# A change to a kernel

A Trainium2 kernel in Tile. Each change is traced through the code before it is run; then its result is given, and at the end why.

## The inputs

From the reference program:

~~~python
D_MODEL = 1024
BATCH = 1
SEQ = 256
DEPTH = 2
D_ATTN = D_MODEL // 2
N_ATTN_HEADS = 8
HEAD_DIM = D_ATTN // N_ATTN_HEADS
N_KV = 2
HEADS_PER_KV = N_ATTN_HEADS // N_KV
D_REC = D_MODEL - D_ATTN
N_REC_BLOCKS = 8
REC_BW = D_REC // N_REC_BLOCKS
L_CMP = 32
STRIDE = 16
L_SLC = 64
N_SEL = 16
N_LOCAL = 2
W_WIN = 512
CMP_HID = 2 * HEAD_DIM
NSA_QB = 64
R_CMP = L_CMP // STRIDE
R_SLC = L_SLC // STRIDE
N_GATES = 3
CONV_W = 4
C_LRU = 8.0
D_FF = 2816
N_EXPERTS = 8
TOP_K = 2
D_FF_EXPERT = 3584
MOE_BLOCK = 256
N_DENSE = (DEPTH + 1) // 2
N_MOE = DEPTH // 2
PLE_DIM = 256
RMS_EPS = 1e-6
NEG_INF = -1e30
KV_W = N_KV * HEAD_DIM
IN_SPLITS = (D_ATTN, KV_W, KV_W, KV_W, KV_W, KV_W, KV_W, N_ATTN_HEADS * N_GATES, D_REC, D_REC)
IN_COLS = sum(IN_SPLITS)
kernel_name = 'hybrid_nsa_rglru_moe_ple'
~~~

The reference program's inputs, by name, type and shape:

~~~text
x: float32 [1, 256, 1024]
p: float32 [2, 1, 256, 256]
attn_norm: float32 [2, 1024]
w_in: float32 [2, 1024, 2328]
cmp_pos: float32 [2, 2, 32, 64]
cmp_w1: float32 [2, 2, 2048, 128]
cmp_w2: float32 [2, 2, 128, 64]
conv_w: float32 [2, 4, 512]
conv_b: float32 [2, 512]
lru_wa: float32 [2, 8, 64, 64]
lru_ba: float32 [2, 512]
lru_wx: float32 [2, 8, 64, 64]
lru_bx: float32 [2, 512]
lru_lambda: float32 [2, 512]
out_norm_attn: float32 [2, 512]
out_norm_rec: float32 [2, 512]
w_out: float32 [2, 1024, 1024]
ffn_norm: float32 [2, 1024]
dense_w_gate: float32 [1, 1024, 2816]
dense_w_up: float32 [1, 1024, 2816]
dense_w_down: float32 [1, 2816, 1024]
router_w: float32 [1, 1024, 8]
moe_w_gate: float32 [1, 8, 1024, 3584]
moe_w_up: float32 [1, 8, 1024, 3584]
moe_w_down: float32 [1, 8, 3584, 1024]
ple_norm: float32 [2, 1024]
ple_w_gate: float32 [2, 1024, 1024]
ple_w_proj: float32 [2, 256, 1024]
final_norm: float32 [1024]
~~~

## The kernel

This version passes the check below. Parts that the changes do not touch are left out, as marked.

~~~python
import itertools
from contextlib import ExitStack
import concourse.bass as bass
import concourse.tile as tile
from concourse import mybir
from concourse.bass import ds
from concourse._compat import with_exitstack
F32 = mybir.dt.float32
F32R = mybir.dt.float32r
I32 = mybir.dt.int32
U32 = mybir.dt.uint32
AF = mybir.ActivationFunctionType
ALU = mybir.AluOpType
AX = mybir.AxisListType
PSUM = bass.MemoryType.PSUM
P = 128
T = 256
NB = 2
# ... lines 19 to 21 left out
H = 8
# ... lines 23 to 25 left out
D_FFE = 3584
NE = 8
PLE = 256
EPS = 1e-6
NEG = -1e30
SLOT = 2048
HALF = 1024
NRAW = 7
NSPL = 5
NRAW2 = 3
NRG = 10
NT2 = 7
# ... lines 38 to 46 stand in the diff
def decoder_trunk(ctx, tc, x, p, attn_norm, w_in, cmp_pos, cmp_w1, cmp_w2, conv_w, conv_b, lru_wa, lru_ba,
                  lru_wx, lru_bx, lru_lambda, out_norm_attn, out_norm_rec, w_out, ffn_norm, dense_w_gate,
                  dense_w_up, dense_w_down, router_w, moe_w_gate, moe_w_up, moe_w_down, ple_norm, ple_w_gate,
                  ple_w_proj, final_norm, out, stop=None):
    nc = tc.nc
    const = ctx.enter_context(tc.tile_pool(name="const", bufs=1))
    ring = ctx.enter_context(tc.tile_pool(name="ring", bufs=NSPL))
    small = ctx.enter_context(tc.tile_pool(name="small", bufs=4))
    psum = ctx.enter_context(tc.tile_pool(name="psum", bufs=8, space=PSUM))
    cnt = [0]
    def uid(s):
        cnt[0] += 1
        return f"{s}_{cnt[0]}"
    def pst(s="ps"):
        return psum.tile([P, 512], F32, name=uid(s), tag="ps")
    def sm(shape, s, dt=F32, tag=None, bufs=4):
        return small.tile(shape, dt, name=uid(s), tag=tag or s, bufs=bufs)
    pieces = []
    order = {}
    def blocks(q):
        w = 512 if WIDE[q] else 1024
        return [(c, min(w, D_FFE - c)) for c in range(0, D_FFE, w)]
    def piece(key, srcs, kc, n, split="k"):
        pieces.append((key, srcs, kc, n, split))
    def cols(w, c0, c1, k0=0, k1=KC):
        return w[k0 * P:k1 * P, c0:c1].rearrange("(k p) n -> p k n", p=P)
    for i in range(DEPTH):
        w = w_in[i]
        def two(nm, hf):
            c0 = {"xr": 1304, "yg": 1816}[nm] + hf * 256
            piece((i, nm, hf), [(slice(0, 256), None, cols(w, c0, c0 + 256))], KC, 256, "c")
# ... lines 78 to 97 left out
        for hf in range(2):
            c0 = hf * 512
            sr = []
            for g in range(2):
                sr.append((slice(0, 512), g, wo[g * 256:g * 256 + 256, c0:c0 + 512].rearrange(
# ... lines 103 to 116 left out
        else:
            def src(w, q, r0, r1, c0, c1):
                def get():
                    v = w[0, ds(order[q], 1)] if q else w[0, 0:1]
                    return [(slice(0, c1 - c0), None,
                             v[:, r0 * P:r1 * P, c0:c1].rearrange("e (k p) n -> p (e k) n", p=P))]
                return get
            def dn(q, j, n):
                for a in range(n // 256):
                    r0 = j + 2 * a
                    piece((q, "eD", j, a), src(moe_w_down, q, r0, r0 + 2, 0, 1024), 2, 1024,
                          "k" if WIDE[q] else None)
            prev = None
            for q in range(NE):
                for c0, n in blocks(q):
                    if (q, c0) == PP_AT:
                        pp()
                    for nm, ww in (("eG", moe_w_gate), ("eU", moe_w_up)):
                        kc = min(4, 2048 // n)
                        for a in range(KC // kc):
                            piece((q, nm, c0 // P, a), src(ww, q, kc * a, kc * a + kc, c0, c0 + n), kc, n,
                                  "k" if WIDE[q] else None)
                    if prev is not None:
                        dn(*prev)
                    prev = q, c0 // P, n
            dn(*prev)
        for hf in range(2):
            for a in range(2):
                piece((i, "pg", hf, a), [(slice(0, 512), None,
                                          cols(ple_w_gate[i], hf * 512, hf * 512 + 512, 4 * a, 4 * a + 4))], 4, 512)
    keys = {pc[0]: n for n, pc in enumerate(pieces)}
    loaded, ready = {}, {}
    nload, nsplit = [0], [0]
    done = [None, None]
    slots = [None]
    pin_loads = [False]
    def emit_load(upto):
        while nload[0] <= min(upto, len(pieces) - 1):
# ... lines 155 to 163 stand in the diff
            rv = raw[:, :kc * n].rearrange("p (k n) -> p k n", n=n)
            for sl, g, ap in (srcs() if callable(srcs) else srcs):
                dst = rv if g is None else rv[g * 64:(g + 1) * 64]
                r = nc.sync.dma_start(dst[:, :, sl], ap)
                if pin_loads[0]:
                    tc.keep_in_program_order(r)
            loaded[key] = raw, rv
    def emit_split(upto):
        while nsplit[0] <= min(upto, len(pieces) - 1):
            key, srcs, kc, n, split = pieces[nsplit[0]]
            emit_load(nsplit[0])
            nsplit[0] += 1
            raw, rv = loaded.pop(key)
            if split is None:
                ready[key] = rv
# ... lines 179 to 186 stand in the diff
                    src = raw.rearrange("p (k c d) -> p k c d", c=2, d=64)[:, :, m]
                    ho, lw = [v.rearrange("p (k d) -> p k d", d=64) for v in (hi, lo)]
                else:
                    src = rv[:, m * k2:(m + 1) * k2] if split == "k" else rv[:, :, m * n2:(m + 1) * n2]
                    ho, lw = hv, lv
                if key[1] == "pg":
                    for k in range(k2):
                        row = 80 + 8 * key[0] + 4 * key[3] + m * k2 + k
                        gc = par[:, row:row + 1]
                        done[0] = nc.scalar.activation(ho[:, k], src[:, k], AF.Copy, scale=gc)
                        done[1] = nc.vector.scalar_tensor_tensor(lw[:, k], src[:, k], gc, f32(ho[:, k]), op0=ALU.mult,
                                                                 op1=ALU.subtract)
                else:
                    done[0] = nc.scalar.activation(ho, src, AF.Copy)
                    done[1] = nc.vector.tensor_tensor(lw, src, f32(ho), op=ALU.subtract)
                out2.append((hv, lv))
            ready[key] = out2
    depth = [1]
    def use(*key, ahead=None):
        emit_split(keys[key] + (depth[0] if ahead is None else ahead))
        return ready.pop(key)
    pinned = [False]
    def MM(*args, **kw):
        r = nc.tensor.matmul(*args, **kw)
        if pinned[0]:
            pinned[0] = False
            tc.keep_in_program_order(r)
        return r
    def pin_pe():
        pinned[0] = True
    def mm3(o, a, b, first, last):
        if len(a) == 1:
            MM(o, lhsT=a[0], rhs=b[0], start=first, stop=last, skip_group_check=True)
            return
        MM(o, lhsT=a[0], rhs=b[0], start=first, stop=False, skip_group_check=True)
        MM(o, lhsT=a[0], rhs=b[1], start=False, stop=False, skip_group_check=True)
        MM(o, lhsT=a[1], rhs=b[0], start=False, stop=last, skip_group_check=True)
    xt = const.tile([P, NB, D], F32)
    gpool = ctx.enter_context(tc.tile_pool(name="gpool", bufs=1))
    def gain(v, pin=False):
        g = gpool.tile([P, D], F32, name=uid("gain"), tag="gain")
        r = nc.gpsimd.dma_start(g, bass.AP(tensor=v.tensor, offset=v.offset, ap=[[0, P], [1, D]]))
        if pin:
            tc.keep_in_program_order(r)
        return [g[:, :512], g[:, 512:]]
    for b in range(NB):
        for hf in range(2):
            nc.sync.dma_start(xt[:, b, hf * 512:hf * 512 + 512], x[0, b * P:(b + 1) * P, hf * 512:hf * 512 + 512])
        if b == 0:
            grow = gpool.tile([P, D], F32, name="grow", tag="gain")
            nc.scalar.dma_start(grow[0:1, :], attn_norm[0:1, :])
            emit_load(0)
    emit_load(1)
    ones = const.tile([P, P], F32)
    nc.gpsimd.memset(ones, 1.0)
    gain0 = []
    for hf in range(2):
        gain0.append(pst("gain"))
        nc.tensor.matmul(gain0[hf], lhsT=ones[0:1, :], rhs=grow[0:1, hf * 512:hf * 512 + 512], start=True, stop=True)
# ... lines 246 to 248 left out
    nc.vector.tensor_scalar(ident, jp, 0.0, None, op0=ALU.is_equal)
    tri = const.tile([P, P], F32)
    nc.vector.tensor_scalar(tri, jp, 0.0, None, op0=ALU.is_gt)
    mhalf = const.tile([P, 1], F32)
    nc.gpsimd.memset(mhalf, -0.5)
    iot = const.tile([P, P + 1], F32)
    nc.gpsimd.iota(iot, pattern=[[1, P + 1]], base=0, channel_multiplier=0, allow_small_or_imprecise_dtypes=True)
# ... lines 256 to 270 left out
    def load_consts():
        emit_load(2)
# ... lines 273 to 275 left out
        emit_load(3)
# ... lines 277 to 282 left out
        emit_load(5)
# ... lines 284 to 287 left out
    bpool = ctx.enter_context(tc.tile_pool(name="bpool", bufs=1))
    bias = bpool.tile([P, H, T], F32, name="bias", tag="bias")
# ... lines 290 to 293 left out
    def lambda_consts():
        lam = par[:, 56:64].rearrange("p (i c) -> p i c", i=2)
        la = sm([P, DEPTH, 4], "la")
        nc.vector.scalar_tensor_tensor(la, lam, -1.0, lam, op0=ALU.mult, op1=ALU.min)
        le = sm([P, DEPTH, 4], "le")
        nc.scalar.activation(le, la, AF.Exp)
        ld = sm([P, DEPTH, 4], "ld")
        nc.vector.tensor_scalar(ld, le, 2.0, None, op0=ALU.add)
        nc.vector.reciprocal(ld, ld)
        lz = sm([P, DEPTH, 4], "lz")
        nc.vector.tensor_tensor(lz, le, ld, op=ALU.mult)
        lz2 = sm([P, DEPTH, 4], "lz2")
        nc.vector.tensor_tensor(lz2, lz, lz, op=ALU.mult)
        acc = sm([P, DEPTH, 4], "lacc")
        nc.vector.tensor_scalar(acc, lz2, 1.0 / 17, None, op0=ALU.mult)
        for m in range(7, 0, -1):
            nc.vector.scalar_tensor_tensor(acc, acc, 1.0 / (2 * m + 1), lz2, op0=ALU.add, op1=ALU.mult)
        nc.vector.scalar_tensor_tensor(acc, acc, 1.0, lz, op0=ALU.add, op1=ALU.mult)
        lm = sm([P, DEPTH, 4], "lm")
        nc.vector.tensor_scalar(lm, lam, -1.0, 0.0, op0=ALU.mult, op1=ALU.max)
        nc.vector.scalar_tensor_tensor(lm, acc, 2.0, lm, op0=ALU.mult, op1=ALU.add)
        nc.vector.tensor_scalar(clam, lm, -4.0, None, op0=ALU.mult)
    def mask_consts(wk):
        nc.vector.tensor_tensor(rws, rws, par[:, 96:104, None].to_broadcast([P, KC, NE]), op=ALU.mult)
# ... lines 318 to 320 left out
        nc.vector.tensor_scalar(mk, dk, 0.0, -NEG, op0=ALU.is_gt, op1=ALU.mult)
        for h in range(H):
            nc.vector.scalar_tensor_tensor(bias[:, h], dk, -2.0 ** -(h + 1), mk, op0=ALU.mult, op1=ALU.add)
        dc = sm([P, NB, 16], "dc", bufs=1)
# ... lines 325 to 327 left out
        mc = sm([P, NB, 16], "mc", bufs=1)
        nc.vector.tensor_scalar(mc, dc, 0.0, -NEG, op0=ALU.is_lt, op1=ALU.mult)
        for h in range(H):
            nc.vector.scalar_tensor_tensor(cbias[:, :, h], dc, 2.0 ** -(h + 1), mc, op0=ALU.mult, op1=ALU.add)
        dv = sm([P, 4, 2], "dv", bufs=1)
        nc.gpsimd.iota(dv, pattern=[[-16, 4], [-64, 2]], base=0, channel_multiplier=1,
                       allow_small_or_imprecise_dtypes=True)
        dv2 = sm([P, 4, 2], "dv2", bufs=1)
# ... lines 336 to 339 left out
        nc.vector.tensor_scalar(dup, dup, 0.0, None, op0=ALU.is_equal)
    hpool = ctx.enter_context(tc.tile_pool(name="hpool", bufs=1))
    xpool = ctx.enter_context(tc.tile_pool(name="xpool", bufs=2))
    hT = [None, None]
    class Norm:
        def __init__(self, v, g=None):
            self.g = g or gain(v)
# ... lines 347 to 350 left out
        def part(self, b, cs, junk=None):
            ss = sm([P, 1], "ss", bufs=6)
            nc.scalar.activation(self.x[b][:, cs] if junk is None else junk, xt[:, b, cs], AF.Square, accum_out=ss)
            v = sm([P, 1], "rv", bufs=6)
            nc.vector.tensor_scalar(v, ss, 1.0 / D, self.v.get(b, EPS), op0=ALU.mult, op1=ALU.add)
# ... lines 356 to 358 left out
        def rstd(self, b):
            r = sm([P, 1], "rr")
# ... lines 361 to 369 left out
        def tr(self, b, pool=None, tag="hT"):
            if self.hT is None:
                self.hT = [(pool or hpool).tile([P, KC, T], F32R, name=uid("hT"), tag=f"{tag}{m}") for m in range(2)]
                hT[:] = self.hT
            for hf in range(2):
# ... lines 375 to 379 left out
                oh, ol = [v[:, 4 * hf:4 * hf + 4, b * P:(b + 1) * P] for v in self.hT]
                ia = nc.scalar.activation(oh, pv, AF.Copy)
                iv = nc.vector.tensor_tensor(ol, pv, f32(oh), op=ALU.subtract)
            return ia, iv
    class GateNorm:
# ... lines 385 to 388 left out
        def half(self, b, hf, junk):
            ss = sm([P, 1], "ss", bufs=6)
            nc.scalar.activation(junk, xt[:, b, hf * 512:hf * 512 + 512], AF.Square, accum_out=ss)
            v = sm([P, 1], "rv", bufs=6)
            nc.vector.tensor_scalar(v, ss, 4.0 / D, self.v.get(b, 4.0 * EPS), op0=ALU.mult, op1=ALU.add)
            self.v[b] = v
            if hf:
                self.r[b] = sm([P, 1], "rr")
                nc.gpsimd.tensor_tensor(self.r[b], v, mhalf, op=ALU.pow)
        def tr(self, b, hf):
# ... lines 399 to 403 left out
            oh, ol = [v[:, 4 * hf:4 * hf + 4, b * P:(b + 1) * P] for v in self.hT]
            nc.scalar.activation(oh, pv, AF.Copy)
            nc.vector.tensor_tensor(ol, pv, f32(oh), op=ALU.subtract)
    def proj_t(w):
        ps = pst()
# ... lines 409 to 418 left out
    class PleProj:
# ... lines 420 to 423 left out
        def transpose(self):
# ... lines 425 to 432 left out
            nc.vector.tensor_tensor(self.t[1], pv, f32(self.t[0]), op=ALU.subtract)
# ... lines 434 to 443 left out
    def mixers(i, wk, norm, nxt):
# ... lines 445 to 453 left out
        wk.tile([P, 1], F32, name=uid("rg"), tag="rg", bufs=NRG)
# ... lines 455 to 491 left out
        def rg_gates(hf, xc):
            o = []
            for v in range(2):
                ps = pst()
                g = rgt("ri")
                for c in range(2):
# ... lines 498 to 500 left out
                    nc.scalar.activation(g[:, c, :T], ps[:, c * T:(c + 1) * T], AF.Tanh, scale=0.5,
                                         bias=hba[:, n:n + 1])
# ... lines 503 to 552 left out
        ps = proj_t(use(i, "kcvc"))
# ... lines 554 to 580 left out
        ps = proj_t(use(i, "k"))
# ... lines 582 to 592 left out
        ps = pst()
# ... lines 594 to 598 left out
        ps = pst()
# ... lines 600 to 619 left out
        def scores(c):
# ... lines 621 to 630 left out
            nm = sm([P, NB, 2, 2], "nm")
            s = sm([P, NB, 2, 2], "sums")
            ev = [(b, g, r, e1[g][:, r] if b else e0[:, g, r]) for b in (1, 0) for g in range(2) for r in range(2)]
            for b, g, r, v in ev:
                n = T if b else P
                nc.vector.tensor_tensor_reduce(
                    out=v, in0=(s1 if b else s0)[g][:, r * n:(r + 1) * n], in1=bias[:, 4 * g + c, T - n:], scale=1.0,
                    scalar=3e38, op0=ALU.add, op1=ALU.min, accum_out=nm[:, b, g, r:r + 1])
            for b, g, r, v in ev:
                nc.scalar.activation(v, v, AF.Exp, scale=-1.0, bias=nm[:, b, g, r:r + 1],
# ... lines 641 to 648 left out
        def attend(c, e0, e1):
# ... lines 650 to 654 left out
            for n in range(3):
# ... lines 656 to 658 left out
                dst = rgt("pt", (512,))
                if n == 1:
                    nc.vector.tensor_copy(dst, ps)
                else:
                    nc.scalar.activation(dst, ps, AF.Copy)
                pt += [dst[:, m * P:(m + 1) * P] for m in range(4)]
            ps = pst()
            for qb in range(NB):
                qc = slice(qb * P, qb * P + P)
                for r in range(2):
                    for jb in range(qb + 1):
                        for g in range(2):
                            lh = vt[:, jb, r * P + g * 64:r * P + g * 64 + 64]
                            MM(ps[g * 64:g * 64 + 64, qc], lhsT=lh, rhs=pt[(2 * g + r) * 3 + qb + jb],
                               start=(r == 0 and jb == 0), stop=False, skip_group_check=True)
                MM(ps[:, qc], lhsT=vcb[:, 2 * c:2 * c + 2].rearrange("p a b -> p (a b)"), rhs=pct[:, qc], start=False,
                   stop=True, skip_group_check=True)
            nc.scalar.activation(att_h[:, c], ps[:, :T], AF.Copy, scale=prm(72, c))
            nc.vector.scalar_tensor_tensor(att_l[:, c], ps[:, :T], prm(72, c), f32(att_h[:, c]), op0=ALU.mult,
                                           op1=ALU.subtract)
            if c == 0:
                nc.scalar.activation(asq, ps[:, :T], AF.Square)
            else:
                sq = wk.tile([P, T], F32, name=uid("asq"), tag="asq2", bufs=2)
                nc.scalar.activation(sq, ps[:, :T], AF.Square)
                nc.gpsimd.tensor_tensor(asq, asq, sq, op=ALU.add)
        p0 = scores(0)
        q_proj(1)
        cps = pst()
        for c in range(4):
            for b in range(NB):
                o = (c * 2 + b) * 32
                MM(cps[:, o:o + 32], lhsT=qt[:, c, b * P:(b + 1) * P], rhs=kcb.rearrange("p g k -> p (g k)"),
                   start=True, stop=True)
        pc = wk.tile([P, NB, H, 16], F32, name=uid("pc"), tag="pc", bufs=1)
        for g in range(2):
            nc.vector.tensor_tensor(pc[:, :, 4 * g:4 * g + 4, :],
                                    cps[:, :256].rearrange("p (c b g k) -> p g b c k", c=4, b=2, g=2)[:, g],
                                    cbias[:, :, 4 * g:4 * g + 4, :], op=ALU.add)
        cm = sm([P, NB, H], "cm")
        nc.vector.tensor_reduce(cm, pc, axis=AX.X, op=ALU.min)
        bc = lambda v: v[:, :, :, None].to_broadcast([P, NB, H, 16])
        nc.vector.tensor_tensor(pc, pc, bc(cm), op=ALU.subtract)
        nc.scalar.activation(pc, pc, AF.Exp, scale=-1.0)
        nc.vector.tensor_tensor(pc, pc, cmask[:, :, None, :].to_broadcast([P, NB, H, 16]), op=ALU.mult)
        cs = sm([P, NB, H], "cs")
        nc.vector.tensor_reduce(cs, pc, axis=AX.X, op=ALU.add)
# ... lines 706 to 716 left out
        w = use(i, "wor", 0, ahead=0)
        wor(0, w, 0)
        ps = pst()
# ... lines 720 to 726 left out
        w = use(i, "wor", 1, ahead=0)
# ... lines 728 to 732 left out
        w = [use(i, "woa", hf, ahead=0) for hf in range(2)]
# ... lines 734 to 756 left out
        def logits(b, hf):
            for k in range(4):
                MM(lg[b][:, :NE], lhsT=xts[b][:, 4 * hf + k], rhs=rws[:, 4 * hf + k], start=(hf + k == 0),
# ... lines 760 to 796 left out
    def dense(i, wk, norm):
# ... lines 798 to 805 left out
        def down(j, ah, al, blocks=(0, 1), w=None, cs=(0, 1)):
            w = w or use(i, "D", j)
            for b in blocks:
                for c in cs:
                    for hf in range(2):
                        mm3(acc[b][hf], (ah[:, c, b * P:(b + 1) * P], al[:, c, b * P:(b + 1) * P]),
                            [v[:, 0, hf * 512:hf * 512 + 512] for v in w[c]], j == 0 and c == 0,
                            j == NJ - 1 and c == 1)
        pend = []
        for j in range(NJ):
# ... lines 816 to 818 left out
            nc.scalar.activation(sl, pg, AF.Silu)
# ... lines 820 to 823 left out
            nc.vector.tensor_tensor(al, sl, f32(ah), op=ALU.subtract)
            if pend and j < NJ - 1:
                down(*pend.pop())
            pend.append((j, ah.rearrange("p (c t) -> p c t", c=2), al.rearrange("p (c t) -> p c t", c=2)))
        nrm = GateNorm(wk, "phT")
        ws = [use(i, "D", v[0], ahead=0) for v in pend]
        for b in range(NB):
            down(*pend[0], (b,), ws[0])
            if b:
                nrm.tr(0, 0)
                down(*pend[1], (b,), ws[1], (0,))
                nrm.tr(0, 1)
                down(*pend[1], (b,), ws[1], (1,))
            else:
                down(*pend[1], (b,), ws[1])
            for hf in range(2):
                xs = xt[:, b, hf * 512:hf * 512 + 512]
                nc.vector.tensor_tensor(xs, xs, acc[b][hf], op=ALU.add)
                nrm.half(b, hf, acc[b][hf])
        return pp.o, nrm
    def moe(i, wk, norm):
# ... lines 845 to 853 left out
        for n in range(2):
            nc.vector.tensor_tensor(one[n], iot[:, None, :NE].to_broadcast([P, NB, NE]),
                                    fi[:, :, n:n + 1].to_broadcast([P, NB, NE]), op=ALU.is_equal)
        mem = wk.tile([P, NB, NE], F32, name="mem")
        nc.vector.tensor_tensor(mem, one[0], one[1], op=ALU.add)
        ps = pst()
        MM(ps[:, :2 * NE], lhsT=tri, rhs=mem.rearrange("p b e -> p (b e)"), start=True, stop=False,
           skip_group_check=True)
        MM(ps[:, NE:2 * NE], lhsT=ones, rhs=mem[:, 0], start=False, stop=True, skip_group_check=True)
        e2 = wk.tile([P, NB, 1], F32, name="e2")
        for b in range(NB):
            nc.vector.tensor_scalar(e2[:, b], m8[:, b, 1:2], m8[:, b, 0:1], norm.r[b], op0=ALU.subtract, op1=ALU.mult)
        marks = {}
        marks["e"] = nc.scalar.activation(e2, e2, AF.Exp)
        gk = wk.tile([P, NB, 2], F32, name="gk")
        nc.vector.tensor_scalar(gk[:, :, 0:1], e2, 1.0, None, op0=ALU.add)
        nc.vector.reciprocal(gk[:, :, 0:1], gk[:, :, 0:1])
        nc.vector.tensor_tensor(gk[:, :, 1:2], gk[:, :, 0:1], e2, op=ALU.mult)
        gm = wk.tile([P, NB, NE], F32, name="gm")
        for n in range(2):
            nc.vector.tensor_tensor(one[n], one[n], gk[:, :, n:n + 1].to_broadcast([P, NB, NE]), op=ALU.mult)
        marks["g"] = nc.vector.tensor_tensor(gm, one[0], one[1], op=ALU.add)
        rk = wk.tile([P, NB, NE], F32, name="rk")
# ... lines 877 to 921 stand in the diff
                marks["v"] = nc.vector.tensor_scalar(oh[:, b], iota, rcol[b], None, op0=ALU.is_equal)
            xh = wk.tile([P, KC, P], F32R if split else F32, name=uid("xh"), tag="xh", bufs=1)
            xl = wk.tile([P, KC, P], F32R, name=uid("xl"), tag="xl", bufs=1) if split else None
            for a in range(2):
                ps = pst()
                for k in range(4):
                    kk = 4 * a + k
                    for b in range(NB):
                        MM(ps[:, k * P:(k + 1) * P], lhsT=h[b][:, kk * P:(kk + 1) * P], rhs=oh[:, b], start=(b == 0),
                           stop=(b == 1))
                o = xh[:, 4 * a:4 * a + 4].rearrange("p k t -> p (k t)")
                marks["a"] = nc.scalar.activation(o, ps, AF.Copy)
                if split:
                    nc.vector.tensor_tensor(xl[:, 4 * a:4 * a + 4].rearrange("p k t -> p (k t)"), ps, f32(o),
                                            op=ALU.subtract)
            return oh, (xh, xl) if split else (xh,)
        def turn(oh):
            ps = pst()
            for b in range(NB):
                nc.tensor.transpose(ps[:, b * P:(b + 1) * P], oh[:, b], ident)
# ... lines 942 to 944 left out
        def y_split(y):
            yh, yl = [wk.tile([P, 512], F32R, name=uid("ys"), tag="t2", bufs=NT2) for _ in range(2)]
            nc.scalar.activation(yh, y, AF.Copy)
            nc.vector.tensor_tensor(yl, y, f32(yh), op=ALU.subtract)
            return yh, yl
        def scatter(sc, gcol, y, b, hf):
            ps = pst()
            for m in range(2):
                MM(ps, lhsT=sc[:, b * P:(b + 1) * P], rhs=y[m], start=(m == 0), stop=(m == 1))
            xs = xt[:, b, hf * 512:hf * 512 + 512]
            nc.vector.scalar_tensor_tensor(xs, ps, gcol[b], xs, op0=ALU.mult, op1=ALU.add)
            return ps
        def scatter_all(sc, gcol, ys):
            for b in range(NB):
                for hf in range(2):
                    scatter(sc, gcol, ys[hf], b, hf)
        def act_t(pg, pu):
            sl = wk.tile([P, 512], F32, name=uid("sl"), tag="t2", bufs=NT2)
            nc.scalar.activation(sl, pg, AF.Silu)
            marks["m"] = nc.vector.tensor_tensor(sl, sl, pu, op=ALU.mult)
            return sl
        def act_split(sl, split):
# ... lines 967 to 974 left out
            nc.vector.tensor_tensor(al, ps, f32(ah), op=ALU.subtract)
# ... lines 976 to 981 left out
        def up(e, nm, j, xg, getw):
            ps = pst("gu")
            for a in range(2):
                w = getw(e, nm, 4 * j, a)
# ... lines 986 to 989 left out
        def down_part(e, j, y, av, w, c, hf):
            mm3(y[hf], [v[:, c * P:(c + 1) * P] for v in av], wcol(w, c % 2, hf), j == 0 and c == 0,
                j == NJ - 1 and c == 3)
        def down(e, j, y, av, getw):
            for a in range(2):
                w = getw(e, "eD", 4 * j, a)
                for c in (2 * a, 2 * a + 1):
                    for hf in range(2):
                        down_part(e, j, y, av, w, c, hf)
        col = lambda t, e: [t[:, b, e:e + 1] for b in range(NB)]
        def over():
            n_over = nc.values_load(novs[0:1, 0:1], min_val=0, max_val=NE - 1)
            with tc.For_i(0, n_over, 1) as n:
                over_one(n)
        def over_one(n):
            sel = wk.tile([P, NE], F32, name="sel")
            nc.vector.scalar_tensor_tensor(sel, ovs, iot[:, ds(n + 1, 1)], ov, op0=ALU.is_equal, op1=ALU.mult)
            jk = wk.tile([P, NB, NE], F32, name="jk")
            rg2 = wk.tile([P, 2, NB], F32, name="rg2")
            for m, src in enumerate((rk, gm)):
                nc.vector.tensor_tensor(jk, src, sel[:, None, :].to_broadcast([P, NB, NE]), op=ALU.mult)
                nc.vector.tensor_reduce(rg2[:, m], jk, axis=AX.X, op=ALU.add)
            ef = wk.tile([P, 1], F32, name="ef")
            nc.vector.tensor_tensor(jk[:, 0], room, sel, op=ALU.mult)
            nc.vector.tensor_reduce(ef, jk[:, 0], axis=AX.X, op=ALU.add)
            nc.vector.tensor_scalar(rg2[:, 0], rg2[:, 0], ef, 64.0, op0=ALU.subtract, op1=ALU.subtract)
            nc.vector.tensor_tensor(jk[:, 0], iot[:, :NE], sel, op=ALU.mult)
            nc.vector.tensor_reduce(ef, jk[:, 0], axis=AX.X, op=ALU.add)
            ei = wk.tile([P, 1], I32, name="ei")
            nc.vector.tensor_copy(ei, ef)
            ev = nc.sync.value_load(ei[0:1, 0:1], min_val=0, max_val=NE - 1)
            oh, xg = gather([rg2[:, 0, b:b + 1] for b in range(NB)], iot[:, 1:], False)
            sc = turn(oh)
            def getw(e, nm, j, a):
                parts = []
                for m in range(4):
                    raw = wk.tile([P, 512], F32, name=uid("raw"), tag="t2", bufs=NT2)
                    if nm == "eD":
                        r0 = j * P + a * 256 + m // 2 * 128
                        src = moe_w_down[0, ds(ev, 1), r0:r0 + 128, m % 2 * 512:m % 2 * 512 + 512]
                    else:
                        r0 = a * 512 + m * 128
                        src = (moe_w_gate if nm == "eG" else moe_w_up)[0, ds(ev, 1), r0:r0 + 128,
                                                                      j * P:j * P + 512]
                    nc.sync.dma_start(raw, src.rearrange("e p n -> p (e n)"))
# ... lines 1035 to 1037 left out
            for j in range(NJ):
                pg = up(0, "eG", j, xg, getw)
                pu = up(0, "eU", j, xg, getw)
                down(0, j, y, act_split(act_t(pg, pu), False), getw)
            scatter_all(sc, [rg2[:, 1, b:b + 1] for b in range(NB)], [y_split(v) for v in y])
        halves = [slice(0, 64), slice(64, 128)]
        def gather64(rcol):
            oh = wk.tile([P, NB, P], F32, name=uid("oh"), tag="oh", bufs=1)
            for b in range(NB):
                nc.vector.tensor_scalar(oh[:, b], iot64.rearrange("p a b -> p (a b)"), rcol[b], None,
                                        op0=ALU.is_equal)
            x64 = wk.tile([P, KC, 64], F32, name=uid("x64"), tag="x64", bufs=1)
            ps = pst()
            for kk in range(KC):
                for b in range(NB):
                    MM(ps[:, kk * 64:kk * 64 + 64], lhsT=h[b][:, kk * P:(kk + 1) * P], rhs=oh[:, b, :64],
                       start=(b == 0), stop=(b == 1))
            nc.scalar.activation(x64.rearrange("p k t -> p (k t)"), ps, AF.Copy)
            return oh, x64
        def up64(q, nm, c0, n, x64):
            ps = pst("gu")
            kc, nh = min(4, 2048 // n), n // 2
            for a in range(KC // kc):
                w = use(q, nm, c0 // P, a)
                for k in range(kc):
                    kk = kc * a + k
                    for g, pr in enumerate(halves):
                        MM(ps[pr, :nh], lhsT=x64[:, kk], rhs=w[:, k, g * nh:(g + 1) * nh], start=(kk == 0),
                           stop=(kk == 7), skip_group_check=True)
            return ps
        def act64(pg, pu, n):
            nh = n // 2
            sl = wk.tile([P, 512], F32, name=uid("sl"), tag="t2", bufs=NT2)
            nc.scalar.activation(sl[:, :nh], pg[:, :nh], AF.Silu)
# ... lines 1072 to 1078 left out
            at = wk.tile([P, 512], F32, name=uid("at"), tag="t2", bufs=NT2)
            nc.scalar.activation(at[:, :nh], ps[:, :nh], AF.Copy)
            return at
        def down64(q, c0, n, y, at):
            nt = n // 256
            for a in range(nt):
                w = use(q, "eD", c0 // P, a)
                for m in range(2):
                    hf, c = divmod(2 * a + m, nt)
                    for g, pr in enumerate(halves):
                        MM(y[0][pr], lhsT=at[:, c * P + hf * 64:c * P + hf * 64 + 64],
                           rhs=w[:, m, g * 512:(g + 1) * 512], start=(c0 + a + m == 0),
                           stop=(c0 + n == D_FFE and 2 * a + m == 2 * nt - 1), skip_group_check=True)
        def turn_oh64(oh):
            ps = pst()
            for b in range(NB):
                nc.tensor.transpose(ps[:, b * P:(b + 1) * P], oh[:, b], ident)
# ... lines 1096 to 1098 left out
        def y_copy(y):
            ys = wk.tile([P, 512], F32, name=uid("ys"), tag="t2", bufs=NT2)
            nc.scalar.activation(ys[:, :256], y[:, :256], AF.Copy)
            nc.vector.tensor_copy(ys[:, 256:], y[:, 256:])
            return ys
        def scatter64(sc, gcol, ys, b):
            ps = [pst() for _ in range(2)]
            for hf, pr in enumerate(halves):
                MM(ps[hf], lhsT=sc[pr, b * P:(b + 1) * P], rhs=ys[pr], start=True, stop=True)
            for hf in range(2):
                xs = xt[:, b, hf * 512:hf * 512 + 512]
                nc.vector.scalar_tensor_tensor(xs, ps[hf], gcol[b], xs, op0=ALU.mult, op1=ALU.add)
# ... lines 1111 to 1119 stand in the diff
            def turn(self):
                self.sc = turn(self.oh) if self.wide else turn_oh64(self.oh)
            def up(self, nm, n):
                if self.wide:
                    return up(self.q, nm, n, self.x, use)
                return up64(self.q, nm, *self.blocks[n], self.x)
            def act(self, pg, pu, n):
                return act_t(pg, pu) if self.wide else act64(pg, pu, self.blocks[n][1])
            def split(self, sl, n):
                return act_split(sl, True) if self.wide else turn64(sl, self.blocks[n][1])
            def down(self, n, av):
                if not self.y:
                    self.y = [pst("y") for _ in range(2 if self.wide else 1)]
                if self.wide:
                    down(self.q, n, self.y, av, use)
                else:
                    down64(self.q, *self.blocks[n], self.y, av)
            def copy_y(self):
                self.ys = [(y_split if self.wide else y_copy)(v) for v in self.y]
            def scatter(self):
                if self.wide:
                    scatter_all(self.sc, self.gcol, self.ys)
# ... lines 1142 to 1167 stand in the diff
                    pp.transpose()
                    pp.load()
                pg = x.up("eG", n)
                while late:
                    late.pop().scatter()
                pu = x.up("eU", n)
                if q == PP_AT[0] and n < 4:
                    pp.step(n // 2, n % 2)
# ... lines 1176 to 1184 stand in the diff
                if pend is not None:
                    px, pn, av = pend
                    px.down(pn, av)
                    if n == 0:
                        px.copy_y()
                        late.append(px)
                if x.wide:
                    with tc.issue_after(done[0].ins), tc.issue_after(done[1].ins):
                        pend = x, n, x.split(sl, n)
                else:
                    pend = x, n, x.split(sl, n)
        depth[0] = 0
        x, n, av = pend
        norm = GateNorm(hpool, "hT")
        x.down(n, av)
        emit_split(keys[(i, "pg", 0, 0)])
        x.copy_y()
        junk = [scatter64(x.sc, x.gcol, x.ys[0], 0)]
        norm.tr(0, 0)
        junk.append(scatter64(x.sc, x.gcol, x.ys[0], 1))
# ... lines 1205 to 1207 left out
        return pp.o, norm, fg
    def ple(i, wk, ppj, prev, norm, last):
        tag, bufs = ("t2", NT2) if last else ("sl", 2)
        ph = prev.hT
        owed = {(0, 2): (0, 1), (0, 4): (1, 0), (0, 6): (1, 1)}
        for hf in range(2):
            w = [use(i, "pg", hf, a, ahead=0) for a in range(2)]
            for b in range(NB):
                if not hf and b and not last:
                    prev.tr(b, 0)
                    prev.tr(b, 1)
                parts = 2 if last and hf and b else 1
                n = 512 // parts
                for q in range(parts):
                    ps = pst()
                    for kk in range(KC):
                        if hf and b and kk == 6 and not last:
                            norm.tr(0)
                        if not hf and last and (b, kk) in owed:
                            prev.tr(*owed[(b, kk)])
                        mm3(ps[:, :n], (ph[0][:, kk, b * P:(b + 1) * P], ph[1][:, kk, b * P:(b + 1) * P]),
                            [v[:, kk % 2, q * n:q * n + n] for v in w[kk // 4][kk % 4 // 2]], kk == 0, kk == 7)
                    c0 = hf * 512 + q * n
                    cs = slice(c0, c0 + n)
                    sl = wk.tile([P, 512], F32, name=uid("sl"), tag=tag, bufs=bufs)
                    nc.scalar.activation(sl[:, :n], ps[:, :n], AF.Tanh, scale=prev.r[b])
                    nc.vector.scalar_tensor_tensor(sl[:, :n], sl[:, :n], 1.0, ppj[:, b, cs], op0=ALU.add,
                                                   op1=ALU.mult)
                    xs = xt[:, b, cs]
                    nc.vector.tensor_tensor(xs, xs, sl[:, :n], op=ALU.add)
# ... lines 1238 to 1254 left out
        for hf in range(2):
            norm.half(b, hf)
        norm.scale(b)
        if b == 0:
            norm.tr(b)
    for i in range(DEPTH):
        with tc.tile_pool(name=f"att{i}", bufs=1, reuse_waits="tile") as wk:
            norm = mixers(i, wk, norm, ffn_norm[i])
        if stop == f"mix{i}":
            return dump()
        with tc.tile_pool(name=f"ffn{i}", bufs=1, reuse_waits="tile") as wk:
            if i == 0:
# ... lines 1267 to 1273 stand in the diff
                return dump()
            last = i == DEPTH - 1
            norm = Norm(None, fg) if last else Norm(attn_norm[i + 1])
            ple(i, wk, ppj, prev, norm, last)
        if stop == f"ple{i}":
            return dump()
_INS = ['x', 'p', 'attn_norm', 'w_in', 'cmp_pos', 'cmp_w1', 'cmp_w2', 'conv_w', 'conv_b', 'lru_wa', 'lru_ba',
        'lru_wx', 'lru_bx', 'lru_lambda', 'out_norm_attn', 'out_norm_rec', 'w_out', 'ffn_norm', 'dense_w_gate',
        'dense_w_up', 'dense_w_down', 'router_w', 'moe_w_gate', 'moe_w_up', 'moe_w_down', 'ple_norm',
        'ple_w_gate', 'ple_w_proj', 'final_norm']
_OUTS = [((1, 256, 1024), 'float32')]
def kernel(**inputs):
# ... lines 1286 to 1292 left out
    for name in _INS:
        a = _np.ascontiguousarray(inputs[name])
        arrays[f"in_{name}_dram"] = a
        args.append(nc.dram_tensor(f"in_{name}_dram", a.shape, _mybir.dt.from_np(a.dtype), kind="ExternalInput").ap())
    for i, (shape, dtype) in enumerate(_OUTS):
        dt = _mybir.dt.from_np(_np.dtype(dtype))
        args.append(nc.dram_tensor(f"out_{i}_dram", shape, dt, kind="ExternalOutput").ap())
# ... lines 1300 to 1303 left out
~~~

## The check

Each version is built for the chip and then run in the instruction-level simulator with its race detector on. The run must end, and the outputs must be finite and agree with the reference within bounds. A version can fail by a data race, a semaphore race, a deadlock, NaN or inf, wrong values, a read of memory that it has not written, or a refusal by the build. The simulator fills memory that was never written with NaN and refuses most reads of bytes that still belong to an earlier tile. Tile gives a tile its slot at its first write; tiles of one tag take their slots in the order in which the code first writes them, while other ready work may be reordered; a deadlock over slots is found when the kernel is built.

## Change 1, to the kernel above

~~~diff
--- before.py
+++ after.py
@@ -38,9 +38,11 @@
 NPRE = 12
 MOE_AHEAD = 1
 PP_AT = (6, 0)
-WIDE = (True, False, True, False, True, False, False, False)
-RANK = (2, 0, 3, 1, 4, 5, 6)
+WIDE = (False, True, False, True, False, False, False, False)
+RANK = (0, 2, 1, 3, 4, 5, 6)
 NWIDE = 2
+OVER_AT = 5
+OVER_LOADS = 12
 def f32(ap):
     return ap.bitcast(F32)
 @with_exitstack
@@ -155,9 +157,13 @@
             key, srcs, kc, n, split = pieces[nload[0]]
             nload[0] += 1
             if slots[0] is not None and len(key) == 4 and key[1][0] == "e":
-                pool, tag, bufs = next(slots[0])
-                if tag == "bias" and key[:3:2] >= PP_AT:
+                q = key[0]
+                hl_free = not WIDE[q] and not (key[1] == "eD" and q < NE - 1 and WIDE[q + 1] and
+                                               key[2] == blocks(q)[-1][0] // P)
+                while True:
                     pool, tag, bufs = next(slots[0])
+                    if not (tag == "bias" and key[:3:2] >= PP_AT or tag == "hl" and not hl_free):
+                        break
             else:
                 pool, tag, bufs = ring, "raw", NRAW
             raw = pool.tile([P, SLOT], F32, name=uid("raw"), tag=tag, bufs=bufs)
@@ -179,8 +185,8 @@
                 continue
             out2 = []
             for m in range(2):
-                hi = ring.tile([P, HALF], F32R, name=uid("hi"), tag="hi", bufs=NSPL)
-                lo = ring.tile([P, HALF], F32R, name=uid("lo"), tag="lo", bufs=NSPL)
+                hl = ring.tile([P, 2, HALF], F32R, name=uid("hl"), tag="hl", bufs=NSPL)
+                hi, lo = hl[:, 0], hl[:, 1]
                 k2, n2 = (kc // 2, n) if split == "k" else (kc, n // 2)
                 hv, lv = [v[:, :k2 * n2].rearrange("p (k n) -> p k n", n=n2) for v in (hi, lo)]
                 if split == "q":
@@ -877,45 +883,39 @@
         with tc.issue_after(marks["g"].ins):
             nc.vector.scalar_tensor_tensor(rk, ps[:, :2 * NE].rearrange("p (b e) -> p b e", b=NB), 1.0, mem,
                                            op0=ALU.add, op1=ALU.mult)
-        ps = pst()
-        MM(ps[:, :NE], lhsT=ones, rhs=mem[:, 0], start=True, stop=False)
-        MM(ps[:, :NE], lhsT=ones, rhs=mem[:, 1], start=False, stop=True)
-        cnt = wk.tile([P, NE], F32, name="cnt")
-        nc.vector.tensor_copy(cnt, ps[:, :NE])
+        cps = pst()
+        MM(cps[:, :NE], lhsT=ones, rhs=mem[:, 0], start=True, stop=False)
+        MM(cps[:, :NE], lhsT=ones, rhs=mem[:, 1], start=False, stop=True)
         N7 = NE - 1
-        b7 = lambda v: v.to_broadcast([P, N7, N7])
-        ct = wk.tile([P, NE], F32, name="ct")
-        nc.vector.scalar_tensor_tensor(ct, iot[:, :NE], -1.0 / 16, cnt, op0=ALU.mult, op1=ALU.add)
-        j7 = wk.tile([P, N7, N7], F32, name="j7")
-        nc.vector.tensor_tensor(j7, b7(ct[:, None, 1:]), b7(ct[:, 1:, None]), op=ALU.is_gt)
-        rank = wk.tile([P, N7], F32, name="rank")
-        nc.vector.tensor_reduce(rank, j7, axis=AX.X, op=ALU.add)
-        s7 = wk.tile([P, N7, N7], F32, name="s7")
-        nc.vector.tensor_tensor(s7, b7(iot[:, :N7, None]), b7(rank[:, None, :]), op=ALU.is_equal)
-        nc.vector.tensor_tensor(j7, s7, b7(iot[:, None, 1:NE]), op=ALU.mult)
-        place = wk.tile([P, N7], F32, name="place")
-        nc.vector.tensor_reduce(place, j7, axis=AX.X, op=ALU.add)
-        placei = wk.tile([P, N7], I32, name="placei")
-        nc.vector.tensor_copy(placei, place)
-        room = wk.tile([P, NE], F32, name="room")
-        nc.gpsimd.memset(room[:, 0:1], 64.0 if WIDE[0] else 0.0)
-        nc.vector.tensor_scalar(room[:, 1:], rank, NWIDE - 0.5, 64.0, op0=ALU.is_lt, op1=ALU.mult)
-        ov = wk.tile([P, NE], F32, name="ov")
-        nc.vector.tensor_tensor(ov, cnt, room, op=ALU.subtract)
-        nc.vector.tensor_scalar(ov, ov, 64.0, None, op0=ALU.is_gt)
-        ovs = wk.tile([P, NE], F32, name="ovs")
-        nc.vector.tensor_tensor_scan(ovs, ones[:, :NE], ov, 0.0, op0=ALU.mult, op1=ALU.add)
-        novs = wk.tile([P, 1], I32, name="novs")
-        nc.vector.tensor_copy(novs, ovs[:, NE - 1:NE])
-        rks, gms = [wk.tile([P, NB, NE], F32, name=nm) for nm in ("rks", "gms")]
-        for src, dst in ((rk, rks), (gm, gms)):
-            nc.vector.tensor_copy(dst[:, :, 0:1], src[:, :, 0:1])
-            for b in range(NB):
-                nc.vector.tensor_tensor(j7, s7, b7(src[:, b, None, 1:]), op=ALU.mult)
-                nc.vector.tensor_reduce(dst[:, b, 1:], j7, axis=AX.X, op=ALU.add)
-        iot64 = wk.tile([P, 2, 64], F32, name="iot64")
+        rt = lambda s, shape, dt=F32: wk.tile([P] + list(shape), dt, name=s)
+        cnt, ct, room, ov, ovs = [rt(s, (NE,)) for s in ("cnt", "ct", "room", "ov", "ovs")]
+        rank, place = [rt(s, (N7,)) for s in ("rank", "place")]
+        j7, s7 = [rt(s, (N7, N7)) for s in ("j7", "s7")]
+        placei, novs = rt("placei", (N7,), I32), rt("novs", (1,), I32)
+        rks, gms = [rt(s, (NB, N7)) for s in ("rks", "gms")]
+        iot64 = rt("iot64", (2, 64))
         for n in range(2):
-            nc.vector.tensor_copy(iot64[:, n], iot[:, 1:65])
+            nc.gpsimd.tensor_copy(iot64[:, n], iot[:, 1:65])
+        nc.gpsimd.memset(room[:, 0:1], 0.0)
+        def ranks():
+            b7 = lambda v: v.to_broadcast([P, N7, N7])
+            nc.vector.tensor_copy(cnt, cps[:, :NE])
+            nc.vector.scalar_tensor_tensor(ct, iot[:, :NE], -1.0 / 16, cnt, op0=ALU.mult, op1=ALU.add)
+            nc.vector.tensor_tensor(j7, b7(ct[:, None, 1:]), b7(ct[:, 1:, None]), op=ALU.is_gt)
+            nc.vector.tensor_reduce(rank, j7, axis=AX.X, op=ALU.add)
+            nc.vector.tensor_tensor(s7, b7(iot[:, :N7, None]), b7(rank[:, None, :]), op=ALU.is_equal)
+            nc.vector.tensor_tensor(j7, s7, b7(iot[:, None, 1:NE]), op=ALU.mult)
+            nc.vector.tensor_reduce(place, j7, axis=AX.X, op=ALU.add)
+            nc.vector.tensor_copy(placei, place)
+            for src, dst in ((rk, rks), (gm, gms)):
+                for b in range(NB):
+                    nc.vector.tensor_tensor(j7, s7, b7(src[:, b, None, 1:]), op=ALU.mult)
+                    nc.vector.tensor_reduce(dst[:, b], j7, axis=AX.X, op=ALU.add)
+            nc.vector.tensor_scalar(room[:, 1:], rank, NWIDE - 0.5, 64.0, op0=ALU.is_lt, op1=ALU.mult)
+            nc.vector.tensor_tensor(ov, cnt, room, op=ALU.subtract)
+            nc.vector.tensor_scalar(ov, ov, 64.0, None, op0=ALU.is_gt)
+            nc.vector.tensor_tensor_scan(ovs, ones[:, :NE], ov, 0.0, op0=ALU.mult, op1=ALU.add)
+            nc.vector.tensor_copy(novs, ovs[:, NE - 1:NE])
         def gather(rcol, iota, split=True):
             oh = wk.tile([P, NB, P], F32, name=uid("oh"), tag="oh", bufs=1)
             for b in range(NB):
@@ -1111,9 +1111,9 @@
             return ps
         class Expert:
             def __init__(self, q):
-                r = RANK[q - 1] + 1 if q else 0
                 self.q, self.wide, self.blocks = q, WIDE[q], blocks(q)
-                self.rcol, self.gcol = col(rks, r), col(gms, r)
+                self.rcol, self.gcol = [col(v[1], RANK[q - 1]) if q else col(v[0], 0)
+                                        for v in ((rk, rks), (gm, gms))]
                 self.y = []
             def gather(self):
                 self.oh, self.x = gather(self.rcol, iot[:, 1:]) if self.wide else gather64(self.rcol)
@@ -1142,26 +1142,23 @@
                 else:
                     for b in range(NB):
                         scatter64(self.sc, self.gcol, self.ys[0], b)
-        if "nofb" not in (stop or ""):
-            pin_loads[0] = True
-            emit_load(keys[(0, "eG", 0, 0)] + NPRE)
-            over()
-            pin_loads[0] = False
+        emit_load(keys[(0, "eG", 0, 0)] + NPRE)
+        ex = [Expert(q) for q in range(NE)]
+        ex[0].gather()
+        marks["d"] = nc.scalar.activation(sm([P, 1], "ahead"), ex[0].oh[:, 0, 0:1], AF.Silu)
+        ranks()
         for q in range(1, NE):
             order[q] = nc.sync.value_load(placei[0:1, RANK[q - 1]:RANK[q - 1] + 1], min_val=1, max_val=NE - 1)
-        depth[0] = 0
+        fg = gain(final_norm, True)
         pend = None
         late = []
-        ex = [Expert(q) for q in range(NE)]
-        ex[0].gather()
-        fg = gain(final_norm, True)
-        marks["d"] = nc.scalar.activation(sm([P, 1], "ahead"), ex[0].oh[:, 0, 0:1], AF.Silu)
-        with tc.issue_after(marks["v"].ins), tc.issue_after(marks["e"].ins):
-            emit_split(keys[(0, "eG", 0, 0)])
-        with tc.issue_after(marks["v"].ins), tc.issue_after(marks["d"].ins):
-            emit_split(keys[(0, "eG", 0, 1)])
         for x in ex:
             q = x.q
+            if q == OVER_AT:
+                pin_loads[0] = True
+                emit_load(keys[(q, "eG", 0, 0)] + OVER_LOADS)
+                over()
+                pin_loads[0] = False
             for n in range(len(x.blocks)):
                 if (q, x.blocks[n][0]) == PP_AT:
                     pp = PleProj(i, wk, "t2", NT2, bpool, "bias")
@@ -1176,9 +1173,6 @@
                 sl = x.act(pg, pu, n)
                 if q + n == 0:
                     x.turn()
-                    depth[0] = MOE_AHEAD
-                    with tc.issue_after(marks["m"].ins):
-                        emit_split(keys[(0, "eG", 4, 0)])
                 if n == len(x.blocks) - 1 and q < NE - 1:
                     ex[q + 1].gather()
                     ex[q + 1].turn()
@@ -1267,7 +1261,7 @@
                 ppj, prev = dense(i, wk, norm)
             else:
                 more = [(ring, "raw", NRAW)] * NRAW + [(bpool, "bias", 1)] + [(wk, "raw2", NRAW2)] * NRAW2
-                more += [(hpool, "hT0", 1), (hpool, "hT1", 1)]
+                more += [(ring, "hl", NSPL)] * NSPL + [(hpool, "hT0", 1), (hpool, "hT1", 1)]
                 slots[0] = itertools.cycle(more)
                 ppj, prev, fg = moe(i, wk, norm)
             if stop == f"ffn{i}":
~~~

### Trace

1. Hunks in order.
- Constants: `WIDE` makes q=1,3 wide and q=0 narrow; `RANK` becomes (0,2,1,3,4,5,6); new `OVER_AT = 5`, `OVER_LOADS = 12`.
- `emit_load`: slot choice loops, skipping "bias" after `PP_AT` and "hl" unless `hl_free`.
- `emit_split`: tags "hi" and "lo" merge into tag "hl", shape [P, 2, HALF] F32R.
- Routing: counts go to PSUM tile `cps`; ranking moves into `ranks()`; `rks`, `gms` shrink to N7 columns; `iot64` and `room[:, 0:1]` are written on gpsimd.
- `Expert`: columns from `rk`/`gm` for q=0, else `rks`/`gms` at `RANK[q - 1]`.
- Prologue: preload, gather, `ranks()`, `value_load`s; `over()`, `depth[0] = 0` and the early `emit_split`s are removed.
- Loop: `over()` at q=5 after `emit_load(... + OVER_LOADS)`.
- `depth[0] = MOE_AHEAD` block removed.
- The slot cycle gains five "hl" entries.

2. Routing. Wide places q=1,3 take ranks `RANK[0]`=0 and `RANK[2]`=1, which agrees with `rank < NWIDE - 0.5` receiving room 64. Expert 0 is narrow with room 0, so overflow starts above 64. In `over_one` the rank minus room minus 64 is matched against `iot[:, 1:]`, 1 to 128. `RANK` is a permutation of 0..6, inside N7. The capacities agree.

3. Preload against `order`. With q=0 narrow, `blocks(0)` is 1024, 1024, 1024, 512. For n=1024, kc=2, so block 0 has 4 eG and 4 eU pieces (offsets 0 to 7) and block 1 has 8 more (8 to 15). `+ NPRE` reaches offset 12, still expert 0, whose source is `w[0, 0:1]`. No `order[q]` is read before the `value_load`s.

4. First reads. `cnt`, `rank`, `s7`, `placei`, `rks`, `gms`, `ov`, `ovs`, `novs` are written in `ranks()`, before the `value_load`s and before q=1 gathers. `room[:, 0:1]` is set before `ov` reads it. `iot64` is written before `gather64`; both gpsimd operands are SBUF. `cps` is held across `ex[0].gather()`, which takes one PSUM tile of eight.

5. "hl" size and dtype. [P, 2, 1024] at 4 bytes is 8192 bytes, the same as a raw [P, 2048] F32 tile. Five slots take 40960 bytes, equal to the former 5×4096×2. Raw tiles in the tag stay F32, so the sync DMA does not cast. Space does not grow.

6. Lookahead. The declared value of `depth[0]` is 1, equal to `MOE_AHEAD`; the diff takes out the assignment of 0 before the loop. Either value only shifts splits by one piece.

7. Slot positions. The cycle has 18 entries: raw 0-6, bias 7, raw2 8-10, hl 11-15, hT0 16, hT1 17. It is taken here to start with the first expert piece. Expert 0's 32 pieces (28 up, 10 down interleaved, less trailing ones) are recounted: blocks give 8, 8+4, 8+4, and for n=512 kc=4, 4+4, total 36. They fill 0-17 twice, so hl is next skipped from q=1. The two trailing eD pieces of q=0 (key[2]=24) lie among q=1's pieces and are denied hl by `hl_free`.

8. Can a narrow raw tile in "hl" block a wide split? Last hl raws of q=0 are offsets 29-33: block 2 eU tail, its dn of block 1, block 3 eG. All are consumed by `up64`/`down64` in program order before q=1's split halves are read, so the splits wait on readers that are issued earlier. In the other direction, q=2 pieces may take hl while q=1's last `dn` (two eD pieces, four hl halves) follows q=2's block 0. Each of q=2's raw hl tiles is written at `use` time or one ahead. Suppose five raw hl tiles among q=2's first eG/eU pieces. Their readers are the `up64` matmuls, issued right after each `use`, and earlier than `px.down`. The eD splits come later in piece order, so they wait on earlier matmuls only. With depth 1, a use of piece k holds at most k and k+1: wide eD0, eD1 need four slots, or eD1 with one narrow raw needs three. Five suffice.

9. Does the preload before the dynamic loop fit? In the code every tile loaded by `emit_load(keys[(5,"eG",0,0)] + 12)` is written before `For_i` and read after it. So each needs, if its load is to run before the loop, a slot whose former tile is released before the loop. On reaching q=5, q=4's block 3 up has been issued; pending is `pend` for q=4 block 3. Already loaded through `use`: dn of q=4 block 2 was consumed at n=3 by `px.down`, as the last pieces before (5,eG,0,0). With depth 1, (5,eG,0,0) itself is loaded. The window is offsets 0-12 of q=5: 4 eG, 4 eU, 2 eD of q=4's last block, then 3 eG of block 1: 13 pieces. q=4, 5 and 6 are narrow, so hl is free, and `key[:3:2]` = (5,0), (4,24), (5,8) are below (6,0), so bias is allowed. Thirteen consecutive entries of an 18-cycle use each tag at most its `bufs` times, provided the tag rotation is released. Raw uses at most 7 with 7 slots, hl 5 of 5, and every earlier tile of these tags was read before q=5. The window fits.

10. What is live across the loop? PSUM: q=4's `y` (one bank). `turn` outputs were copied out. `over_one` needs two y plus pg, pu and transients, within the other seven. Tag "oh" has `bufs=1`: `ex[5].gather()` and `ex[5].turn()` ran at q=4's last block, so `oh` has no reader after the loop and `gather` in the loop can take it. `x64` is a separate tag from "xh"; q=3's `xh` is released.

11. Tag "t2", NT2=7. `pend = x, n, x.split(sl, n)` for q=4 is `turn64`'s result, the `at` tile of tag "t2", read by `px.down` after the loop. That leaves six slots. Inside the loop, per j: `getw` writes four t2 tiles per call, two calls per `up`; each is read by its matmuls at once. `act_t` holds `sl`, and `act_split` allocates in lines left out. In `down`, four raw tiles plus the activation tile(s) are live: the 4 parts are all allocated before the first matmul, plus `ah`, 5 tiles, with `sl` released. At the end two `y_split`s need 4. With `at` held that is 6 of 7. The scheduler allocates slots from a free pool, so a held tile does not stall rotation. `late` is empty, since q=3's scatter ran at q=4, n=1.

12. The `sc` tile. `ex[5].sc` from `turn_oh64` and `ex[4].sc` are both live across the loop: q=4 scatters at q=5, n=1, and q=5 later. `over_one` calls `sc = turn(oh)`, a third live tile. Outside the loop, at q's last block `ex[q+1].turn()` runs while `ex[q].sc` is unread and `ex[q-1].sc` is done, so the passing code needs only two. In the passing code `over()` ran with none live. The allocation lines of both turns are left out, so tag and `bufs` cannot be read. If they share a tag sized to that need of two, the third tile waits on scatters placed after the loop, a slot cycle found at build. If the tags differ, or three slots exist, the wide q=3 tile is free.

13. Weighing. Indices, first writes, capacities, PSUM and the preload window close on printed lines, and Tile orders the `xt` updates. No printed line gives a certain fault. The riskiest new access is the loop at q=5 with tiles held across it: "t2" has a margin of one and the `sc` count rises to three against a prior need of two. The printed demand for `sc` rises with no matching change in the diff, which makes a slot deadlock at build the likeliest first failure, ahead of a pass.

Verdict before the run: it deadlocks (chance of passing: 40 in 100).

### Result

The version deadlocked.

~~~text
DeadlockException: Deadlock detected!
Tile ps_1281_8166 (needed by I-8125, BassTileLoopBlock from kernel.py::1002) is waiting for a slot of tag 'ps' of pool 'psum' (bufs=8); only 1 of that tag's slots is held (by y_1225_7870), but this control-flow block can't start until as many are free as its body uses.
If the tiles on a line above must be live at the same time, raise bufs= for their tag or give some of them another tag.
  line 1294, in kernel: with _tile.TileContext(nc) as tc:
~~~

## Trying a fix

The message puts the block at the `For_i` of `over()`. Its body must find free as many 'ps' slots as it uses, and `y_1225` holds one of the 8. Every `pst` shares that tag, and the body allocates many more than eight: `gather` two, `scatter_all` four, two `up` calls per j. So it asks for all 8. Step 10 counted simultaneous tiles and allowed seven. Moving `over()` to q=5 set this off: `pend` then holds q=4's last block, whose `down` and `copy_y` release `y` only after the loop. A repair has to finish q=4 before `over()`. Stopping at `copy_y` would leave `ys` in tag "t2", which the body also draws on, as would leaving `at` there, so the scatter must come first too; that also frees q=4's `sc`.

~~~diff
--- before.py
+++ after.py
@@ -1158,4 +1158,9 @@
                 pin_loads[0] = True
                 emit_load(keys[(q, "eG", 0, 0)] + OVER_LOADS)
+                px, pn, av = pend
+                px.down(pn, av)
+                px.copy_y()
+                px.scatter()
+                pend = None
                 over()
                 pin_loads[0] = False
~~~

After the drain no 'ps' tile and no "t2" tile of q=4 crosses the loop. The two eD pieces stand at offsets 8 and 9 of q=5, inside the 13 preloaded, and their `use` leaves q=5's narrow eG and eU views in `ready`. `pend is not None` already skips the empty case, so q=4 is neither repeated nor put in `late`. One `sc`, that of q=5, stays live; its left-out tag and `bufs`, and registers across the loop, are the remaining risks. Chance of passing: 80 in 100.

The patched version passed the check.

The run confirms that the build no longer deadlocks and that the check passes; the patched version was not run on a chip. The patch cures the fault, and gives up q=4's finish overlapping q=5's first block. "has to finish q=4" is too strong: `y` could have its own tag that the loop body does not draw on, with fewer 'ps' slots, and `at` likewise a tag other than "t2"; no run tried it, and the line where `over_one` makes its own `y` is left out. No run tested the scatter alone, so "must come first too" is unproven.

## Why change 1 failed

The deciding rule comes from the message: a control-flow block "can't start until as many are free as its body uses". Use here is what the body draws, up to the tag's `bufs`, and not its peak of live tiles. Before the change `over()` ran ahead of `ex[0].gather()`, when no expert had a `y` and `pend` did not yet exist, so no expert's 'ps' tile crossed the loop.

On a chip. The build stops while the instructions are being ordered, so no program exists and nothing reaches a chip.

The trace in hindsight. The outcome was foretold by a wrong cause: steps 12 and 13 blamed `sc`, on left-out lines. The patched version scatters q=4 early and leaves only `ex[5].sc` held, so whether three would fit was not run.

Step 10 saw `y` but closed it: "within the other seven" is false for a loop block. Step 13's claim that PSUM closes on printed lines falls with it. Step 11's "a held tile does not stall rotation" does not settle what a loop block needs; whether `at` in "t2" would also block was not run.

Step 7's "total 36" is false: 8 + 12 + 12 + 8 = 40. Its "32 pieces" is likewise 40, or 42 with the two trailing ones, "10 down" is 12 interleaved, and "fill 0-17 twice" leaves four over. Step 8's "block 2 eU tail" is false: offsets 29-31 are eD and 32-33 are eG.

To carry over. When a control-flow block such as `tc.For_i` stands where other tiles are live, list each tile first written before it and last read after it. For each such tag, compare the free slots with the number the body draws, up to the tag's `bufs`, not with the body's peak of live tiles.
